# A change to a kernel

A Trainium2 kernel in Tile for eight cores. Each change is traced through the code before it is run; then its result is given, and at the end why.

## The inputs

From the reference program:

~~~python
D_MODEL = 1024
BATCH = 1
SEQ = 512
DEPTH = 1
GRID_W = 64
CTX_LEN = 256
D_MIX = D_MODEL
D_POOL = D_MIX // 2
POOL_WINDOWS = (2, 4, 8, 16)
POOL_GW = D_POOL // len(POOL_WINDOWS)
D_ATTN = D_MIX - D_POOL
NA_HEADS = 8
NA_HEAD_DIM = D_ATTN // NA_HEADS
NA_KH_MAX = 8
NA_KW = 16
D_IN = D_POOL + 3 * D_ATTN
PEER_HEADS = 8
PEER_NKEYS = 128
PEER_N_EXPERTS = PEER_NKEYS * PEER_NKEYS
PEER_TOPK = 16
PEER_DKEY = 256
PEER_TOKEN_BLOCK = 128
N_MOD = 6
EPS = 1e-6
kernel_name = 'hybrid_pool_natten_peer_dit_layer'
_drawn_inputs = setup_float32
def setup_float32(seed: int = 0) -> dict:
    key = jax.random.key(0)
    ks = jax.random.split(key, 18)
    f32 = jnp.float32
    D = D_MODEL
    def nrm(k, shape, s):
        return jax.random.normal(k, shape, f32) * s
    return {
        'x': nrm(ks[0], (BATCH, SEQ, D), 1.0),
        'c': nrm(ks[1], (BATCH, D), 1.0),
        'ctx': nrm(ks[2], (BATCH, CTX_LEN, D), 1.0),
        'c_ctx': nrm(ks[3], (D,), 1.0),
        'ada_w': nrm(ks[4], (DEPTH, D, N_MOD * D), 0.5 * D ** -0.5),
        'ada_b': nrm(ks[5], (DEPTH, N_MOD * D), 0.01),
        'norm1_g': 1.0 + nrm(ks[6], (DEPTH, D), 0.05),
        'w_in': nrm(ks[7], (DEPTH, D, D_IN), D ** -0.5),
        'pool_w': nrm(ks[8], (DEPTH, len(POOL_WINDOWS), POOL_GW, POOL_GW), POOL_GW ** -0.5),
        'pool_scale': 1.0 + nrm(ks[9], (DEPTH, D_POOL), 0.1),
        'na_rpb': nrm(ks[10], (DEPTH, NA_HEADS, 2 * NA_KH_MAX - 1, 2 * NA_KW - 1), 0.2),
        'w_out': nrm(ks[11], (DEPTH, D_MIX, D), D_MIX ** -0.5),
        'norm2_g': 1.0 + nrm(ks[12], (DEPTH, D), 0.05),
        'peer_wq': nrm(ks[13], (DEPTH, D, PEER_HEADS * PEER_DKEY), D ** -0.5),
        'peer_keys': nrm(ks[14], (DEPTH, PEER_HEADS, 2, PEER_NKEYS, PEER_DKEY // 2), (PEER_DKEY // 2) ** -0.5),
        'peer_u': nrm(ks[15], (DEPTH, PEER_N_EXPERTS, D), D ** -0.5),
        'peer_v': nrm(ks[16], (DEPTH, PEER_N_EXPERTS, D), 0.5),
        'final_g': 1.0 + nrm(ks[17], (D,), 0.05),
    }
def setup_float32(seed=0):
    import zlib
    import numpy as np
    out = dict(_drawn_inputs(seed))
    spreads = {}
    factors = {'ctx': 2.667, 'ada_b': 4.277, 'norm1_g': 4.156, 'na_rpb': 8.0, 'norm2_g': 2.827}
    for name, (base, spread) in spreads.items():
        noise = np.random.default_rng([zlib.crc32(name.encode()), seed]).standard_normal(out[name].shape)
        drawn = base * np.exp(spread * noise) if base else spread * noise
        out[name] = jnp.asarray(drawn.astype(out[name].dtype))
    for name, factor in factors.items():
        out[name] = (out[name] * factor).astype(out[name].dtype)
    return out
def setup_inputs():
    return {k: jnp.asarray(v).astype(jnp.bfloat16) for k, v in setup_float32(0).items()}
~~~

## The kernel

This version passes the check below. Parts that the changes do not touch are left out, as marked.

~~~python
import numpy as np
import ml_dtypes
import concourse.bass as bass
import concourse.tile as tile
from concourse import mybir
BF = mybir.dt.bfloat16
F32 = mybir.dt.float32
I32 = mybir.dt.int32
ACTF = mybir.ActivationFunctionType
ALU = mybir.AluOpType
AX = mybir.AxisListType
GROUPS = [list(range(8))]
EPS = 1e-6
NEG = -1.0e30
CORES = ("core_a", "core_b", "hbm")
CAND = [(0, 1, 16), (1, 1, 8), (2, 2, 5), (4, 4, 3), (8, 8, 1)]
NC_CAND = sum(n * m for _, n, m in CAND)
def input_shard_spec():
    return {
        "ada_w": (None, None, CORES),
        "ada_b": (None, CORES),
        "na_rpb": (None, CORES, None, None),
        "peer_wq": (None, None, CORES),
        "peer_keys": (None, CORES, None, None, None),
        "peer_u": (None, CORES, None),
        "peer_v": (None, CORES, None),
    }
def _perm():
    return np.array([r * 64 + wb * 8 + w for wb in range(8) for r in range(8) for w in range(8)])
def _pool_band():
    out = np.zeros((8, 512, 512), np.float32)
    for pid in range(8):
        w = (2, 4, 8, 16)[pid // 2]
        for t in range(512):
            lo, hi = max(t - w // 2, 0), min(t + w // 2, 512)
            out[pid, lo:hi, t] += 1.0 / (hi - lo)
            out[pid, t, t] -= 1.0
    return out[:, _perm(), :].astype(ml_dtypes.bfloat16)
def _masks():
    m = np.zeros((128, 3, 8, 32), np.float32)
    for v, (wb, jb) in enumerate(((0, 0), (16, 8), (48, 32))):
        for wr in range(16):
            w = wb + 15 - wr
            c0 = min(max(w - 8, 0), 48)
            for j in range(32):
                if not (c0 <= jb + j < c0 + 16):
                    for rr in range(8):
                        m[rr * 16 + wr, v, :, j] = NEG
    return m.reshape(128, 768).astype(ml_dtypes.bfloat16)
def _flip():
    f = np.zeros((128, 128), np.float32)
    for wb in range(2):
        for r in range(8):
            for w in range(8):
                f[(7 - r) * 16 + 15 - (wb * 8 + w), wb * 64 + r * 8 + w] = 1.0
    return f
def kernel(tc, ins, outs):
    nc = tc.nc
    out = outs[0]
    pid = nc.partition_id()
    eye = np.eye(128, dtype=np.float32)
    cblob = np.concatenate(
        [eye, _flip(), np.ones((128, 128), np.float32),
         np.tile(np.arange(128, dtype=np.float32), (128, 1))], axis=1).astype(ml_dtypes.bfloat16)
    c_cb = nc.inline_tensor(np.ascontiguousarray(cblob), name="cblob")
    code = [i * 16 + j for (i0, n, m) in CAND for i in range(i0, i0 + n) for j in range(m)]
    iblob = np.concatenate(
        [np.tile(np.arange(128), 2), np.array(code), np.arange(16) * 16, np.arange(16)]).astype(np.int32)
    NI = iblob.shape[0]
    c_ib = nc.inline_tensor(np.tile(iblob, (128, 1)), name="iblob")
    c_mask = nc.inline_tensor(_masks(), name="nmask")
    c_band = nc.inline_tensor(_pool_band(), name="pband")
    rpb_scr = nc.dram_tensor("rpb_scr", [15, 80], BF)
    x1_scr = nc.dram_tensor("x1_scr", [64, 1024], F32)
    rpb_scr2 = nc.dram_tensor("rpb_scr2", [16, 15, 48], BF)
    g2_scr = nc.dram_tensor("g2_scr", [1024], F32)
    import contextlib
    with contextlib.ExitStack() as es:
        per = es.enter_context(tc.sbuf_pool(name="per", bufs=1))
        psp = es.enter_context(tc.psum_pool(name="ps", bufs=8))
        def ps(dt=F32, shape=None):
            if shape is None:
                shape = [128, 512] if dt == F32 else [128, 1024]
            return psp.tile(shape, dt, name="psb", tag="psb")
        def pt(shape, dt, name, pool=None, **kw):
            return (pool or per).tile(shape, dt, name=name, **kw)
        cb = pt([128, 512], BF, "cb")
        ident, flip, ones, iota_bf = cb[:, 0:128], cb[:, 128:256], cb[:, 256:384], cb[:, 384:512]
        ib = pt([128, NI], I32, "ib")
        uT = pt([128, 8, 2048], BF, "uT")
        vs = pt([128, 16, 1024], BF, "vs")
        Mh = pt([128, 8, 256], BF, "Mh")
        mods = pt([128, 8, 12], F32, "mods")
        modv = mods[:].rearrange("p r (i c) -> p (r i) c", c=2)
        n1g = pt([128, 8], BF, "n1g")
        n2g = pt([128, 8], BF, "n2g")
        A1 = pt([128, 8], F32, "A1")
        A1c = pt([128, 8], F32, "A1c")
        A2 = pt([128, 8], F32, "A2")
# ... lines 100 to 108 stand in the diff
        p1 = tc.sbuf_pool(name="p1", bufs=1)
        with p1 as q1:
            cv = pt([128, 8, 2], BF, "cv", q1)
            xs = pt([128, 4, 1024], BF, "xs", q1)
            cs = pt([128, 2, 1024], BF, "cs", q1, tag="C")
            adaw = pt([128, 8, 768], BF, "adaw", q1, tag="A")
            adab = pt([128, 6], BF, "adab", q1)
            win = pt([128, 8, 4, 64], BF, "win", q1)
            xo = pt([64, 1024], BF, "xo", q1)
            bm = pt([128, 3, 8, 32], BF, "bm", q1)
            bs = pt([128, 8, 48], BF, "bs", q1)
            band = pt([128, 4, 512], BF, "band", q1, tag="D")
            wqs = pt([128, 8, 256], BF, "wqs", q1)
            keys = pt([128, 2, 128], BF, "keys", q1)
            wo = pt([128, 8, 1024], BF, "wo", q1)
            wop = pt([128, 4, 1024], BF, "wop", q1)
            pw = pt([128, 4, 128], BF, "pw", q1)
            psc = pt([128, 4], BF, "psc", q1)
            rp = pt([15, 80], BF, "rp", q1)
            nc.sync.dma_start(out=cb[:], in_=c_cb[:, :])
            nc.gpsimd.dma_start(out=cv[:, :, 0], in_=ins["c"][0].rearrange("(p k) -> p k", k=8))
            nc.gpsimd.dma_start(out=cv[:, :, 1], in_=ins["c_ctx"].rearrange("(p k) -> p k", k=8))
            xv = ins["x"][0].rearrange("(r a b w) d -> a b r w d", r=8, a=4, b=2)
            for t in range(4):
                for b in range(2):
                    nc.sync.dma_start(out=xs[64 * b:64 * b + 64, t, :], in_=xv[t, b])
            nc.sync.dma_start(out=cs[:], in_=ins["ctx"][0].rearrange("(t p) d -> p t d", p=128))
            for h in range(2):
                nc.scalar.dma_start(out=adaw[:, 4 * h:4 * h + 4, :], in_=ins["ada_w"][0].rearrange("(p k) n -> p k n", k=8)[:, 4 * h:4 * h + 4, :])
            nc.gpsimd.dma_start(out=adab[:], in_=ins["ada_b"][0].rearrange("(i p) -> p i", p=128))
            nc.gpsimd.dma_start(out=n1g[:], in_=ins["norm1_g"][0].rearrange("(k p) -> p k", p=128))
            for si, s in enumerate((1, 2, 0, 3)):
                nc.sync.dma_start(
                    out=win[:, :, si, :],
                    in_=ins["w_in"][0].rearrange("(k p) (s c) -> p k s c", p=128, s=4)[:, :, s, bass.ds(pid * 64, 64)])
            nc.vector.memset(rp[:], 0.0)
            nc.gpsimd.dma_start(out=rp[:, 24:55], in_=ins["na_rpb"][0, 0])
            nc.gpsimd.dma_start(out=rpb_scr[:, :], in_=rp[:])
            nc.gpsimd.dma_start(out=rpb_scr2[:, :, :], in_=bass.AP(rpb_scr, 8, [[1, 16], [80, 15], [1, 48]]))
            nc.gpsimd.dma_start(out=bs[:].rearrange("p i c -> p (i c)"), in_=bass.AP(rpb_scr2, 0, [[48, 8], [720, 16], [1, 384]]))
            nc.gpsimd.dma_start(out=bm[:], in_=c_mask[:, :].rearrange("p (v i j) -> p v i j", v=3, i=8))
            nc.sync.dma_start(out=band[:], in_=c_band[bass.ds(pid, 1), :, :].rearrange("o (a p) t -> p (o a) t", p=128))
            nc.sync.dma_start(out=xo[:], in_=ins["x"][0, bass.ds(pid * 64, 64), :])
            nc.sync.dma_start(out=wqs[:], in_=ins["peer_wq"][0].rearrange("(k p) n -> p k n", p=128))
            nc.gpsimd.dma_start(out=keys[:], in_=ins["peer_keys"][0, 0].rearrange("a n d -> n a d"))
            nc.gpsimd.dma_start(out=pw[:], in_=ins["pool_w"][0].rearrange("g c d -> c g d"))
            nc.gpsimd.dma_start(out=psc[:], in_=ins["pool_scale"][0].rearrange("(g d) -> d g", d=128))
            nc.gpsimd.dma_start(out=n2g[:], in_=ins["norm2_g"][0].rearrange("(k p) -> p k", p=128))
# ... lines 157 to 163 stand in the diff
                nc.sync.dma_start(out=ut[:], in_=ins["peer_u"][0, 256 * t:256 * t + 256, :].rearrange("(j p) d -> p j d", p=128))
                us.append(ut)
            for t in range(4):
                nc.sync.dma_start(out=vs[:, 4 * t:4 * t + 4, :], in_=ins["peer_v"][0, 512 * t:512 * t + 512, :].rearrange("(j p) d -> p j d", p=128))
            e = pt([128, 16], F32, "sil_e", q1)
            sl = pt([128, 8, 2], BF, "sl", q1)
            cvf = cv[:].rearrange("p k c -> p (k c)")
            nc.scalar.activation(e[:], cvf, ACTF.Exp, scale=-1.0)
            nc.vector.tensor_scalar(e[:], e[:], 1.0, None, op0=ALU.add)
            nc.vector.reciprocal(e[:], e[:])
            nc.vector.tensor_tensor(sl[:].rearrange("p k c -> p (k c)"), e[:], cvf, op=ALU.mult)
            mps = ps()
            for i in range(6):
                for k in range(8):
                    nc.tensor.matmul(mps[:, 2 * i:2 * i + 2], adaw[:, k, 128 * i:128 * i + 128], sl[:, k, :], start=(k == 0), stop=(k == 7))
            mym = pt([128, 6, 2], F32, "mym", q1)
            nc.vector.tensor_tensor(mym[:], mps[:, 0:12].rearrange("p (i c) -> p i c", c=2),
                                    adab[:].unsqueeze(2).to_broadcast([128, 6, 2]), op=ALU.add)
            with tc.collective(replica_groups=GROUPS, shared_outs=[mods[:]], sems=1) as cc:
                inc = cc.remote_dma_broadcast_einops(mods[:], mym[:].rearrange("p i c -> p (i c)"), remote_sem=cc.sems[0], repeat="R p f -> S p R f")
                cc.wait_inc(cc.sems[0], inc, acquire=[mods[:]])
            xnT = pt([128, 8, 768], BF, "xnT", q1)
            ssq = pt([128, 6], F32, "ssq", q1)
            rst = pt([128, 6], F32, "rst", q1)
            for t in range(6):
                src = xs[:, t, :] if t < 4 else cs[:, t - 4, :]
                jk = q1.tile([128, 1024], BF, name="jk", tag="jk", bufs=1)
                if t % 2 == 0:
                    nc.scalar.activation(jk[:], src, ACTF.Square, accum_out=ssq[:, t:t + 1])
                else:
                    nc.vector.scalar_tensor_tensor(jk[:], src, 1.0, src, op0=ALU.mult, op1=ALU.mult, accum_out=ssq[:, t:t + 1])
            for t in range(6):
                src = xs[:, t, :] if t < 4 else cs[:, t - 4, :]
                lnv = q1.tile([128, 1], F32, name="lnv", tag="lnv", bufs=6)
                nc.scalar.activation(lnv[:], ssq[:, t:t + 1], ACTF.Ln, scale=1.0 / 1024, bias=epsb[:])
                nc.scalar.activation(rst[:, t:t + 1], lnv[:], ACTF.Exp, scale=-0.5)
                xn = q1.tile([128, 1024], BF, name="xn", tag="xn", bufs=2)
                nc.vector.tensor_scalar(xn[:], src, rst[:, t:t + 1], None, op0=ALU.mult)
                tp = ps(BF)
                for k in range(8):
                    nc.tensor.transpose(tp[:, 128 * k:128 * k + 128], xn[:, 128 * k:128 * k + 128], ident)
                dst = xnT[:, :, 128 * t:128 * t + 128]
                tpv = tp[:].rearrange("p (k t) -> p k t", k=8)
                if t % 2 == 0:
                    nc.scalar.copy(dst, tpv)
                else:
                    nc.vector.tensor_copy(dst, tpv)
            for m, (dst, gn, sci, col) in enumerate(((A1, n1g, 1, 0), (A1c, n1g, 1, 1), (A2, n2g, 4, 0))):
                nc.vector.scalar_tensor_tensor(dst[:], modv[:, 8 * sci:8 * sci + 8, col], 1.0, gn[:], op0=ALU.add, op1=ALU.mult)
            hT = pt([128, 8, 768], BF, "hT", q1, tag="A")
            for k in range(8):
                nc.vector.tensor_scalar(hT[:, k, 0:512], xnT[:, k, 0:512], A1[:, k:k + 1], modv[:, k, 0:1], op0=ALU.mult, op1=ALU.add)
                nc.vector.tensor_scalar(hT[:, k, 512:768], xnT[:, k, 512:768], A1c[:, k:k + 1], modv[:, k, 1:2], op0=ALU.mult, op1=ALU.add)
            qT = pt([64, 512], BF, "qT", q1)
            kT = pt([64, 768], BF, "kT", q1)
            qk = ps()
            for k in range(8):
                nc.tensor.matmul(qk[:], win[:, k, 0:2, :].rearrange("p s c -> p (s c)"), hT[:, k, 0:512], start=(k == 0), stop=(k == 7))
            nc.scalar.mul(qT[:], qk[0:64, :], 0.125)
            nc.vector.tensor_copy(kT[:, 0:512], qk[64:128, :])
            kc = ps()
            for k in range(8):
                nc.tensor.matmul(kc[0:64, 0:256], win[:, k, 1, :], hT[:, k, 512:768], start=(k == 0), stop=(k == 7))
            nc.scalar.copy(kT[:, 512:768], kc[0:64, 0:256])
            vsb = pt([128, 9, 64], BF, "vsb", q1)
            pwin = pt([128, 4, 64], BF, "pwin", q1)
            for ch in range(9):
                o = ps()
                pool_too = ch < 7 and ch % 2 == 0
                c0 = 64 if not pool_too else 0
                t0 = 64 * ch if ch < 7 else 512 + 128 * (ch - 7)
                for k in range(8):
                    nc.tensor.matmul(o[:, c0:128], hT[:, k, t0:t0 + 128], win[:, k, 2:4, :].rearrange("p s c -> p (s c)")[:, c0:128], start=(k == 0), stop=(k == 7))
                if pool_too:
                    nc.vector.tensor_copy(pwin[:, ch // 2, :], o[:, 0:64])
                nc.scalar.copy(vsb[:, ch, :], o[:, 64:128])
            catT = pt([128, 512], BF, "catT", q1)
            bp = pt([128, 3, 4, 8, 8], BF, "bp", q1)
            for v in range(3):
                nc.vector.tensor_tensor(bp[:, v], bs[:, :, 16 - 8 * v:48 - 8 * v].rearrange("p i (c j) -> p c i j", c=4), bm[:, v].rearrange("p i (c j) -> p c i j", c=4), op=ALU.add)
            for a in range(4):
# ... lines 245 to 247 left out
                sp = ps()
                nc.tensor.matmul(sp[:, 0:256], lq, kT[:, 64 * jb:64 * jb + 256], start=True, stop=False)
                nc.tensor.matmul(sp[:, 0:256], flip, bp[:, v].rearrange("p c i j -> p (c i j)"), start=False, stop=True)
                nc.tensor.matmul(sp[:, 256:512], lq, kT[:, 512:768], start=True, stop=True)
                nmx = q1.tile([128, 1], F32, name="nmx", tag="nmx", bufs=4)
                nc.vector.tensor_reduce(nmx[:], sp[:], AX.X, ALU.max, negate=True)
                pe = q1.tile([128, 512], BF, name="pe", tag="pe", bufs=2)
                rs = q1.tile([128, 1], F32, name="rs", tag="rs", bufs=4)
                nc.scalar.activation(pe[:], sp[:], ACTF.Exp, bias=nmx[:], accum_out=rs[:])
                nc.vector.reciprocal(rs[:], rs[:])
                nc.vector.tensor_scalar(pe[:], pe[:], rs[:], None, op0=ALU.mult)
                tp = ps(BF)
                for c4 in range(4):
                    nc.tensor.transpose(tp[:, 128 * c4:128 * c4 + 128], pe[:, 128 * c4:128 * c4 + 128], ident)
                pT = q1.tile([128, 512], BF, name="pT", tag="pT", bufs=2)
                nc.scalar.copy(pT[:], tp[:, 0:512])
                ot = ps()
# ... lines 265 to 269 left out
            pl = ps()
            for b in range(4):
                nc.tensor.matmul(pl[64:128, :], pwin[:, b, :], band[:, b, :], start=(b == 0), stop=(b == 3))
            nc.scalar.copy(catT[64:128, :], pl[64:128, :])
            tpw = ps(BF)
            for g in range(4):
                nc.tensor.transpose(tpw[:, 128 * g:128 * g + 128], pw[:, g, :], ident)
            pwT = pt([128, 4, 128], BF, "pwT", q1)
            nc.vector.tensor_tensor(pwT[:], tpw[:, 0:512].rearrange("p (g c) -> p g c", g=4),
                                    psc[:].unsqueeze(2).to_broadcast([128, 4, 128]), op=ALU.mult)
            for r in range(8):
                g, hh = divmod(r, 2)
                for n in range(2):
                    mp = ps()
                    nc.tensor.matmul(mp[64:128, :], pwT[:, g, 64 * hh:64 * hh + 64], wop[:, g, 512 * n:512 * n + 512], start=True, stop=True)
                    if n == 0:
                        nc.scalar.copy(wo[64:128, r, 512 * n:512 * n + 512], mp[64:128, :])
                    else:
                        nc.vector.tensor_copy(wo[64:128, r, 512 * n:512 * n + 512], mp[64:128, :])
            xoT = pt([128, 8, 64], F32, "xoT", q1)
            tpo = ps(BF)
            for k in range(8):
                nc.tensor.transpose(tpo[:, 64 * k:64 * k + 64], xo[:, 128 * k:128 * k + 128], ident[0:64, 0:64])
            nc.vector.tensor_copy(xoT[:].rearrange("p k l -> p (k l)"), tpo[:, 0:512])
            tk = ps(BF)
            kyT = pt([128, 2, 128], BF, "kyT", q1)
            for a in range(2):
                nc.tensor.transpose(tk[:, 128 * a:128 * a + 128], keys[:, a, :], ident)
            nc.scalar.copy(kyT[:].rearrange("p a n -> p (a n)"), tk[:, 0:256])
            wqT = pt([128, 2, 8, 128], BF, "wqT", q1, tag="C")
            for a in range(2):
                tw = ps(BF)
                for k in range(8):
                    nc.tensor.transpose(tw[:, 128 * k:128 * k + 128], wqs[:, k, 128 * a:128 * a + 128], ident)
                nc.scalar.copy(wqT[:, a].rearrange("p k d -> p (k d)"), tw[:])
            for k2 in range(4):
                mp = ps()
                for kk in range(2):
                    for a in range(2):
                        nc.tensor.matmul(mp[:, 256 * kk + 128 * a:256 * kk + 128 * a + 128], wqT[:, a, 2 * k2 + kk, :], kyT[:, a, :], start=True, stop=True)
                nc.vector.tensor_copy(Mh[:, 2 * k2:2 * k2 + 2, :].rearrange("p k n -> p (k n)"), mp[:])
            call = pt([128, 8, 64], BF, "call", q1)
            with tc.collective(replica_groups=GROUPS, shared_outs=[call[:]], sems=1) as cc:
                inc = cc.remote_dma_broadcast_einops(call[:], catT[:].rearrange("p (s l) -> p s l", s=8), remote_sem=cc.sems[0], rearrange="R p S f -> S p R f")
                cc.wait_inc(cc.sems[0], inc, acquire=[call[:]])
            xp = ps()
            for k in range(8):
                for r in range(8):
                    nc.tensor.matmul(xp[:, 64 * k:64 * k + 64], wo[:, r, 128 * k:128 * k + 128], call[:, r, :], start=(r == 0), stop=(r == 7))
            for k in range(8):
                nc.vector.scalar_tensor_tensor(x1T[:, k, :], xp[:, 64 * k:64 * k + 64], modv[:, 16 + k, 0:1], xoT[:, k, :], op0=ALU.mult, op1=ALU.add)
            sq = pt([128, 8, 64], BF, "sq", q1)
            nc.scalar.activation(sq[:], x1T[:], ACTF.Square)
            sm = ps()
            for k in range(8):
                nc.tensor.matmul(sm[:, 0:64], ones, sq[:, k, :], start=(k == 0), stop=(k == 7))
            rr = pt([128, 64], F32, "rr", q1)
            nc.scalar.activation(rr[:], sm[:, 0:64], ACTF.Ln, scale=1.0 / 1024, bias=epsb[:])
            nc.scalar.activation(rr[:], rr[:], ACTF.Exp, scale=-0.5)
            xr = pt([128, 8, 64], F32, "xr", q1)
            nc.vector.tensor_tensor(xr[:], x1T[:], rr[:].unsqueeze(1).to_broadcast([128, 8, 64]), op=ALU.mult)
            for k in range(8):
                nc.vector.tensor_scalar(h2T[:, k, :], xr[:, k, :], A2[:, k:k + 1], modv[:, 24 + k, 0:1], op0=ALU.mult, op1=ALU.add)
            with tc.collective(replica_groups=GROUPS, shared_outs=[h2all[:]], sems=1) as cc:
                inc = cc.remote_dma_broadcast_einops(h2all[:].rearrange("p k (r l) -> p k r l", r=8), h2T[:], remote_sem=cc.sems[0], repeat="R p k l -> S p k R l")
                cc.wait_inc(cc.sems[0], inc, acquire=[h2all[:]])
            for j in range(16):
                tu = ps(BF)
                for k in range(8):
                    nc.tensor.transpose(tu[:, 128 * k:128 * k + 128], us[j // 2][:, j % 2, 128 * k:128 * k + 128], ident)
                dst = uT[:, :, 128 * j:128 * j + 128]
                if j % 2 == 0:
                    nc.scalar.copy(dst, tu[:].rearrange("p (k e) -> p k e", k=8))
                else:
                    nc.vector.tensor_copy(dst, tu[:].rearrange("p (k e) -> p k e", k=8))
            idf = pt([128, 128], F32, "idf", q1)
            nc.vector.tensor_copy(idf[:], ident)
            x1r = pt([64, 1024], F32, "x1r", q1, tag="D")
            for n in range(2):
                tx = ps()
                for k in range(4):
# ... lines 351 to 484 stand in the diff
~~~

## The check

Each version is built for the chip and then run in the instruction-level simulator with its race detector on. The run must end, and the outputs must be finite and agree with the reference within bounds. A version can fail by a data race, a semaphore race, a deadlock, NaN or inf, wrong values, a read of memory that it has not written, or a refusal by the build. The simulator fills memory that was never written with NaN and refuses most reads of bytes that still belong to an earlier tile. Tile gives a tile its slot at its first write; tiles of one tag take their slots in the order in which the code first writes them, while other ready work may be reordered; a deadlock over slots is found when the kernel is built.

## Change 1, to the kernel above

~~~diff
--- before.py
+++ after.py
@@ -100,9 +100,6 @@
         x1T = pt([128, 8, 64], F32, "x1T")
         h2T = pt([128, 8, 64], BF, "h2T")
         h2all = pt([128, 8, 512], BF, "h2all")
-        x1f = pt([128, 512], F32, "x1f")
-        g2b = pt([128, 512], F32, "g2b")
-        fgb = pt([128, 512], BF, "fgb")
         epsb = pt([128, 1], F32, "epsb")
         nc.vector.memset(epsb[:], EPS)
         up = es.enter_context(tc.sbuf_pool(name="up", bufs=2))
@@ -157,7 +154,6 @@
             nc.sync.dma_start(out=wop[:], in_=ins["w_out"][0, 0:512, :].rearrange("(g p) d -> p g d", p=128))
             nc.sync.dma_start(out=wo[0:64], in_=ins["w_out"][0, 512:1024, :].rearrange("(r p) d -> p r d", p=64))
             nc.sync.dma_start(out=ib[:], in_=c_ib[:, :])
-            nc.gpsimd.dma_start(out=fgb[:], in_=bass.AP(ins["final_g"], 0, [[0, 64], [512, 2], [1, 512]]))
             us = []
             for t in range(8):
                 ut = up.tile([128, 2, 1024], BF, name="ut", tag="ut", bufs=3)
@@ -351,134 +347,168 @@
                     nc.tensor.transpose(tx[0:64, 128 * k:128 * k + 128], x1T[:, 4 * n + k, :], idf[:])
                 nc.vector.tensor_copy(x1r[:, 512 * n:512 * n + 512], tx[0:64, :])
             nc.sync.dma_start(out=x1_scr[:, :], in_=x1r[:])
-            for q in range(4):
-                nc.sync.dma_start(out=x1f[32 * q:32 * q + 32, :], in_=bass.AP(x1_scr, 1024 * q, [[4096, 16], [512, 2], [1, 512]]))
             g2t = pt([128, 8], F32, "g2t", q1)
             nc.vector.tensor_copy(g2t[:], modv[:, 40:48, 0])
             nc.sync.dma_start(out=g2_scr[:].rearrange("(k p) -> p k", p=128), in_=g2t[:])
-            nc.sync.dma_start(out=g2b[:], in_=bass.AP(g2_scr, 0, [[0, 64], [512, 2], [1, 512]]))
         with tc.sbuf_pool(name="p2", bufs=1, reuse_waits="tile") as q2:
             GA = pt([128, 16, 4, 128], BF, "GA", q2)
+            x1f = pt([32, 4, 512], F32, "x1f", q2)
+            g2b = pt([32, 512], F32, "g2b", q2)
+            fgb = pt([32, 512], BF, "fgb", q2)
+            for q in range(4):
+                nc.sync.dma_start(out=x1f[:, q, :], in_=bass.AP(x1_scr, 1024 * q, [[4096, 16], [512, 2], [1, 512]]))
+            nc.sync.dma_start(out=g2b[:], in_=bass.AP(g2_scr, 0, [[0, 16], [512, 2], [1, 512]]))
+            nc.gpsimd.dma_start(out=fgb[:], in_=bass.AP(ins["final_g"], 0, [[0, 16], [512, 2], [1, 512]]))
+            c_pair = nc.inline_tensor(np.kron(np.eye(16), np.ones((2, 2))).astype(np.float32), name="cpair")
+            prm = pt([32, 32], F32, "prm", q2)
+            nc.sync.dma_start(out=prm[:], in_=c_pair[:, :])
             T1 = pt([128, 4, 2, 16], F32, "T1", q2)
             cand = pt([128, 4, NC_CAND], F32, "cand", q2)
             TV = pt([128, 4, 16], F32, "TV", q2)
             pk = pt([128, 4, 3, 16], BF, "pk", q2)
             gx = pt([16, 4, 3, 8, 16], BF, "gx", q2)
-            for q in range(4):
-                sp = ps()
-                for k in range(8):
-                    nc.tensor.matmul(sp[:, 0:256], h2all[:, k, q::4], Mh[:, k, :], start=(k == 0), stop=(k == 7))
-                S = q2.tile([128, 256], F32, name="S", tag="S", bufs=2)
-                nc.vector.scalar_tensor_tensor(S[:].bitcast(I32), sp[:, 0:256].bitcast(I32), -128, ib[:, 0:256], op0=ALU.bitwise_and, op1=ALU.bitwise_or)
-                S2 = q2.tile([128, 256], F32, name="S2", tag="S2", bufs=2)
-                for a in range(2):
-                    sl_ = slice(128 * a, 128 * a + 128)
-                    nc.vector.max(T1[:, q, a, 0:8], S[:, sl_])
-                    nc.vector.match_replace(S2[:, sl_], T1[:, q, a, 0:8], S[:, sl_], NEG)
-                    nc.vector.max(T1[:, q, a, 8:16], S2[:, sl_])
-                o = 0
-                for (i0, n, m) in CAND:
-                    nc.vector.tensor_tensor(
-                        cand[:, q, o:o + n * m].rearrange("p (i j) -> p i j", j=m),
-                        T1[:, q, 0, i0:i0 + n].unsqueeze(2).to_broadcast([128, n, m]),
-                        T1[:, q, 1, 0:m].unsqueeze(1).to_broadcast([128, n, m]), op=ALU.add)
-                    o += n * m
-                cq = cand[:, q, :]
-                nc.vector.scalar_tensor_tensor(cq.bitcast(I32), cq.bitcast(I32), -256, ib[:, 256:256 + NC_CAND], op0=ALU.bitwise_and, op1=ALU.bitwise_or)
-                nc.vector.max(TV[:, q, 0:8], cq)
-                C2 = q2.tile([128, NC_CAND], F32, name="C2", tag="C2", bufs=2)
-                nc.vector.match_replace(C2[:], TV[:, q, 0:8], cq, NEG)
-                nc.vector.max(TV[:, q, 8:16], C2[:])
-            gd = pt([128, 4, 16], F32, "gd", q2)
-            gs = pt([128, 4], F32, "gs", q2)
-            nc.vector.tensor_tensor(gd[:], TV[:], TV[:, :, 0:1].to_broadcast([128, 4, 16]), op=ALU.subtract)
-            nc.scalar.activation(gd[:], gd[:], ACTF.Exp)
-            nc.vector.tensor_reduce(gs[:], gd[:], AX.X, ALU.add)
-            nc.vector.reciprocal(gs[:], gs[:])
-            nc.vector.tensor_tensor(pk[:, :, 2, :], gd[:], gs[:].unsqueeze(2).to_broadcast([128, 4, 16]), op=ALU.mult)
-            io = 256 + NC_CAND
-            for a in range(2):
-                ij = q2.tile([128, 4, 16], I32, name="ij", tag="ij", bufs=2)
-                nc.vector.tensor_scalar(ij[:], TV[:].bitcast(I32), 0xF0 if a == 0 else 0x0F, None, op0=ALU.bitwise_and)
-                ix = q2.tile([128, 4, 16], I32, name="ix", tag="ix", bufs=2)
-                nc.vector.tensor_scalar(ix[:], T1[:, :, a, :].bitcast(I32), 0x7F, None, op0=ALU.bitwise_and)
-                eq = q2.tile([128, 4, 16, 16], BF, name="eq", tag="eq", bufs=2)
-                cst = ib[:, io + 16 * a:io + 16 * a + 16]
-                for q in range(4):
-                    nc.vector.tensor_tensor(eq[:, q], ij[:, q].unsqueeze(2).to_broadcast([128, 16, 16]),
-                                            cst.unsqueeze(1).to_broadcast([128, 16, 16]), op=ALU.is_equal)
-                    nc.vector.tensor_tensor(eq[:, q], eq[:, q], ix[:, q].unsqueeze(1).to_broadcast([128, 16, 16]), op=ALU.mult)
-                with nc.allow_low_precision(reason="one nonzero term, an integer below 128"):
-                    nc.vector.tensor_reduce(pk[:, :, a, :], eq[:], AX.X, ALU.add)
-            with tc.collective(replica_groups=GROUPS, shared_outs=[gx[:]], sems=1) as cc:
-                inc = cc.remote_dma_broadcast_einops(gx[:].rearrange("l q a r k -> l (q a) r k"), pk[:].rearrange("p q a k -> p (q a) k"), remote_sem=cc.sems[0], rearrange="R (S l) g k -> S l g R k")
-                cc.wait_inc(cc.sems[0], inc, acquire=[gx[:]])
-            pr = ps(BF)
-            for a in range(3):
-                for q in range(4):
-                    nc.tensor.transpose(pr[:, (a * 4 + q) * 16:(a * 4 + q) * 16 + 16], gx[:, q, a].rearrange("l r k -> l (r k)"), ident[0:16, 0:16])
-            pair = pt([128, 3, 64], F32, "pair", q2)
-            nc.vector.tensor_copy(pair[:].rearrange("p a t -> p (a t)"), pr[:, 0:192])
-            for j in range(16):
+            def u_tile(j):
                 ap_ = ps()
                 for k in range(8):
                     nc.tensor.matmul(ap_[:], uT[:, k, 128 * j:128 * j + 128], h2all[:, k, :], start=(k == 0), stop=(k == 7))
                 nc.scalar.activation(GA[:, j], ap_[:].rearrange("p (m q) -> p q m", q=4), ACTF.Gelu)
-            yacc = pt([128, 512], BF, "yacc", q2)
-            for q in range(4):
-                GS = q2.tile([128, 8, 16, 16], BF, name="GS", tag="GS", bufs=2)
-                for t4 in range(4):
-                    gp = ps()
-                    for tt in range(4):
-                        t = 16 * q + 4 * t4 + tt
-                        o2 = q2.tile([128, 128], BF, name="o2", tag="o2", bufs=8)
-                        o1 = q2.tile([128, 128], BF, name="o1", tag="o1", bufs=8)
-                        nc.vector.tensor_scalar(o2[:], iota_bf, pair[:, 1, t:t + 1], None, op0=ALU.is_equal)
-                        nc.vector.tensor_scalar(o1[:], iota_bf, pair[:, 0, t:t + 1], pair[:, 2, t:t + 1], op0=ALU.is_equal, op1=ALU.mult)
-                        nc.tensor.matmul(gp[:, 128 * tt:128 * tt + 128], o2[:], o1[:], start=True, stop=True)
-                    nc.scalar.copy(GS[:, :, :, 4 * t4:4 * t4 + 4].rearrange("p s j l -> p l (s j)"),
-                                   gp[:].rearrange("p (l f) -> p l f", l=4))
+            GSs, Wts = {}, {}
+            def g_group(q, t4):
+                if t4 == 0:
+                    GSs[q] = q2.tile([128, 8, 16, 16], BF, name="GS", tag="GS", bufs=2)
+                GS = GSs[q]
+                gp = ps()
+                for tt in range(4):
+                    t = 16 * q + 4 * t4 + tt
+                    o2 = q2.tile([128, 128], BF, name="o2", tag="o2", bufs=8)
+                    o1 = q2.tile([128, 128], BF, name="o1", tag="o1", bufs=8)
+                    nc.vector.tensor_scalar(o2[:], iota_bf, pair[:, 1, t:t + 1], None, op0=ALU.is_equal)
+                    nc.vector.tensor_scalar(o1[:], iota_bf, pair[:, 0, t:t + 1], pair[:, 2, t:t + 1], op0=ALU.is_equal, op1=ALU.mult)
+                    nc.tensor.matmul(gp[:, 128 * tt:128 * tt + 128], o2[:], o1[:], start=True, stop=True)
+                nc.scalar.copy(GS[:, :, :, 4 * t4:4 * t4 + 4].rearrange("p s j l -> p l (s j)"),
+                               gp[:].rearrange("p (l f) -> p l f", l=4))
+            def g_send(q):
+                GS = GSs[q]
                 GR = q2.tile([128, 8, 16, 16], BF, name="GR", tag="GR", bufs=2)
                 with tc.collective(replica_groups=GROUPS, shared_outs=[GR[:]], sems=1) as cc:
                     inc = cc.remote_dma_broadcast_einops(GR[:].rearrange("p r j l -> p r (j l)"), GS[:].rearrange("p s j l -> p s (j l)"), remote_sem=cc.sems[0], rearrange="R p S f -> S p R f")
                     cc.wait_inc(cc.sems[0], inc, acquire=[GR[:]])
                 Wt = q2.tile([128, 16, 8, 16], BF, name="Wt", tag="Wt", bufs=2)
-                for j4 in range(4):
-                    js = slice(4 * j4, 4 * j4 + 4)
-                    for j in range(4 * j4, 4 * j4 + 4):
-                        nc.vector.tensor_tensor(Wt[:, j], GR[:, :, j, :], GA[:, j, q].rearrange("p (r l) -> p r l", r=8), op=ALU.mult)
-                pa = q2.tile([128, 1024], BF, name="pa", tag="pa", bufs=2)
-                vp = [ps(), ps()]
+                Wts[q] = Wt
                 for j in range(16):
+                    nc.vector.tensor_tensor(Wt[:, j], GR[:, :, j, :], GA[:, j, q].rearrange("p (r l) -> p r l", r=8), op=ALU.mult)
+            def v_tile(q, n, vp):
+                for j in range(16):
+                    nc.tensor.matmul(vp[:], Wts[q][:, j].rearrange("p r l -> p (r l)"), vs[:, j, 512 * n:512 * n + 512], start=(j == 0), stop=(j == 15))
+            yos = {}
+            def v_post(q, pa):
+                ya_ = q2.tile([32, 512], BF, name="yacc", tag="yacc", bufs=2)
+                with tc.collective(replica_groups=GROUPS, shared_outs=[ya_[:]], shared_ins=[pa[:]], sems=1) as cc:
+                    inc = cc.remote_dma_broadcast_einops(ya_[:], pa[:].rearrange("p (h f) -> p h f", h=2), remote_sem=cc.sems[0], reduce="R (S l) h f -> S (l h) f", op=ALU.add)
+                    cc.wait_inc(cc.sems[0], inc, acquire=[ya_[:]], acquire_for_writing=[pa[:]])
+                y = q2.tile([32, 512], F32, name="y", tag="y", bufs=2)
+                nc.vector.tensor_tensor(y[:], ya_[:], g2b[:], op=ALU.mult)
+                nc.vector.tensor_tensor(y[:], y[:], x1f[:, q, :], op=ALU.add)
+                yj = q2.tile([32, 512], BF, name="yj", tag="yj", bufs=2)
+                ss = q2.tile([32, 1], F32, name="ss", tag="ss", bufs=2)
+                nc.vector.scalar_tensor_tensor(yj[:], y[:], 1.0, y[:], op0=ALU.mult, op1=ALU.mult, accum_out=ss[:])
+                sps = ps()
+                nc.tensor.matmul(sps[0:32, 0:1], prm[:], ss[:], start=True, stop=True)
+                rf = q2.tile([32, 1], F32, name="rf", tag="rf", bufs=2)
+                nc.scalar.activation(rf[:], sps[0:32, 0:1], ACTF.Ln, scale=1.0 / 1024, bias=epsb[0:32])
+                nc.scalar.activation(rf[:], rf[:], ACTF.Exp, scale=-0.5)
+                yo = q2.tile([32, 512], BF, name="yo", tag="yo", bufs=2)
+                nc.vector.scalar_tensor_tensor(yo[:], y[:], rf[:], fgb[:], op0=ALU.mult, op1=ALU.mult)
+                ya = q2.tile([32, 8, 512], BF, name="ya", tag="ya", bufs=2)
+                with tc.collective(replica_groups=GROUPS, shared_outs=[ya[:]], sems=1) as cc:
+                    inc = cc.remote_dma_broadcast_einops(ya[:], yo[:], remote_sem=cc.sems[0], repeat="R p f -> S p R f")
+                    cc.wait_inc(cc.sems[0], inc, acquire=[ya[:]])
+                for h in range(2):
+                    (nc.sync, nc.scalar)[h].dma_start(out=ov[q, :, h], in_=ya[h:32:2])
+            ov = out[0].rearrange("(r l q) (h f) -> q l h r f", r=8, q=4, h=2)
+            PEO = {mybir.EngineType.PE}
+            with tc.manual_schedule(engines=PEO):
+                for q in range(4):
+                    sp = ps()
+                    for k in range(8):
+                        nc.tensor.matmul(sp[:, 0:256], h2all[:, k, q::4], Mh[:, k, :], start=(k == 0), stop=(k == 7))
+                    S = q2.tile([128, 256], F32, name="S", tag="S", bufs=2)
+                    nc.vector.scalar_tensor_tensor(S[:].bitcast(I32), sp[:, 0:256].bitcast(I32), -128, ib[:, 0:256], op0=ALU.bitwise_and, op1=ALU.bitwise_or)
+                    S2 = q2.tile([128, 256], F32, name="S2", tag="S2", bufs=2)
+                    for a in range(2):
+                        sl_ = slice(128 * a, 128 * a + 128)
+                        nc.vector.max(T1[:, q, a, 0:8], S[:, sl_])
+                        nc.vector.match_replace(S2[:, sl_], T1[:, q, a, 0:8], S[:, sl_], NEG)
+                        nc.vector.max(T1[:, q, a, 8:16], S2[:, sl_])
+                    o = 0
+                    for (i0, n, m) in CAND:
+                        nc.vector.tensor_tensor(
+                            cand[:, q, o:o + n * m].rearrange("p (i j) -> p i j", j=m),
+                            T1[:, q, 0, i0:i0 + n].unsqueeze(2).to_broadcast([128, n, m]),
+                            T1[:, q, 1, 0:m].unsqueeze(1).to_broadcast([128, n, m]), op=ALU.add)
+                        o += n * m
+                    cq = cand[:, q, :]
+                    nc.vector.scalar_tensor_tensor(cq.bitcast(I32), cq.bitcast(I32), -256, ib[:, 256:256 + NC_CAND], op0=ALU.bitwise_and, op1=ALU.bitwise_or)
+                    nc.vector.max(TV[:, q, 0:8], cq)
+                    C2 = q2.tile([128, NC_CAND], F32, name="C2", tag="C2", bufs=2)
+                    nc.vector.match_replace(C2[:], TV[:, q, 0:8], cq, NEG)
+                    nc.vector.max(TV[:, q, 8:16], C2[:])
+                for j in range(7):
+                    u_tile(j)
+                gd = pt([128, 4, 16], F32, "gd", q2)
+                gs = pt([128, 4], F32, "gs", q2)
+                nc.vector.tensor_tensor(gd[:], TV[:], TV[:, :, 0:1].to_broadcast([128, 4, 16]), op=ALU.subtract)
+                nc.scalar.activation(gd[:], gd[:], ACTF.Exp)
+                nc.vector.tensor_reduce(gs[:], gd[:], AX.X, ALU.add)
+                nc.vector.reciprocal(gs[:], gs[:])
+                nc.vector.tensor_tensor(pk[:, :, 2, :], gd[:], gs[:].unsqueeze(2).to_broadcast([128, 4, 16]), op=ALU.mult)
+                io = 256 + NC_CAND
+                for a in range(2):
+                    ij = q2.tile([128, 4, 16], I32, name="ij", tag="ij", bufs=2)
+                    nc.vector.tensor_scalar(ij[:], TV[:].bitcast(I32), 0xF0 if a == 0 else 0x0F, None, op0=ALU.bitwise_and)
+                    ix = q2.tile([128, 4, 16], I32, name="ix", tag="ix", bufs=2)
+                    nc.vector.tensor_scalar(ix[:], T1[:, :, a, :].bitcast(I32), 0x7F, None, op0=ALU.bitwise_and)
+                    eq = q2.tile([128, 4, 16, 16], BF, name="eq", tag="eq", bufs=2)
+                    cst = ib[:, io + 16 * a:io + 16 * a + 16]
+                    for q in range(4):
+                        nc.vector.tensor_tensor(eq[:, q], ij[:, q].unsqueeze(2).to_broadcast([128, 16, 16]),
+                                                cst.unsqueeze(1).to_broadcast([128, 16, 16]), op=ALU.is_equal)
+                        nc.vector.tensor_tensor(eq[:, q], eq[:, q], ix[:, q].unsqueeze(1).to_broadcast([128, 16, 16]), op=ALU.mult)
+                    with nc.allow_low_precision(reason="one nonzero term, an integer below 128"):
+                        nc.vector.tensor_reduce(pk[:, :, a, :], eq[:], AX.X, ALU.add)
+                with tc.collective(replica_groups=GROUPS, shared_outs=[gx[:]], sems=1) as cc:
+                    inc = cc.remote_dma_broadcast_einops(gx[:].rearrange("l q a r k -> l (q a) r k"), pk[:].rearrange("p q a k -> p (q a) k"), remote_sem=cc.sems[0], rearrange="R (S l) g k -> S l g R k")
+                    cc.wait_inc(cc.sems[0], inc, acquire=[gx[:]])
+                pr = ps(BF)
+                for a in range(3):
+                    for q in range(4):
+                        nc.tensor.transpose(pr[:, (a * 4 + q) * 16:(a * 4 + q) * 16 + 16], gx[:, q, a].rearrange("l r k -> l (r k)"), ident[0:16, 0:16])
+                pair = pt([128, 3, 64], F32, "pair", q2)
+                nc.vector.tensor_copy(pair[:].rearrange("p a t -> p (a t)"), pr[:, 0:192])
+                gg = [(q, t4) for q in range(4) for t4 in range(4)]
+                def gnext(n):
+                    for _ in range(n):
+                        q, t4 = gg.pop(0)
+                        g_group(q, t4)
+                        if t4 == 3:
+                            g_send(q)
+                u_tile(7)
+                u_tile(8)
+                for j in range(9, 16):
+                    gnext(1)
+                    u_tile(j)
+                for q in range(4):
+                    pa = q2.tile([128, 1024], BF, name="pa", tag="pa", bufs=2)
+                    vp = [ps(), ps()]
                     for n in range(2):
-                        nc.tensor.matmul(vp[n][:], Wt[:, j].rearrange("p r l -> p (r l)"), vs[:, j, 512 * n:512 * n + 512], start=(j == 0), stop=(j == 15))
-                nc.scalar.copy(pa[:, 0:512], vp[0][:])
-                nc.vector.tensor_copy(pa[:, 512:1024], vp[1][:])
-                rsd = yacc[32 * q:32 * q + 32, :]
-                with tc.collective(replica_groups=GROUPS, shared_outs=[rsd], shared_ins=[pa[:]], sems=1) as cc:
-                    inc = cc.remote_dma_broadcast_einops(rsd, pa[:].rearrange("p (h f) -> p h f", h=2), remote_sem=cc.sems[0], reduce="R (S l) h f -> S (l h) f", op=ALU.add)
-                    cc.wait_inc(cc.sems[0], inc, acquire=[rsd], acquire_for_writing=[pa[:]])
-            y = pt([128, 512], F32, "y", q2)
-            nc.vector.tensor_tensor(y[:], yacc[:], g2b[:], op=ALU.mult)
-            nc.vector.tensor_tensor(y[:], y[:], x1f[:], op=ALU.add)
-            yj = pt([128, 512], BF, "yj", q2)
-            ss = pt([128, 1], F32, "ss", q2)
-            nc.scalar.activation(yj[:], y[:], ACTF.Square, accum_out=ss[:])
-            c_pair = nc.inline_tensor(np.kron(np.eye(64), np.ones((2, 2))).astype(np.float32), name="cpair")
-            prm = pt([128, 128], F32, "prm", q2)
-            nc.sync.dma_start(out=prm[:], in_=c_pair[:, :])
-            sps = ps()
-            nc.tensor.matmul(sps[:, 0:1], prm[:], ss[:], start=True, stop=True)
-            rf = pt([128, 1], F32, "rf", q2)
-            nc.scalar.activation(rf[:], sps[:, 0:1], ACTF.Ln, scale=1.0 / 1024, bias=epsb[:])
-            nc.scalar.activation(rf[:], rf[:], ACTF.Exp, scale=-0.5)
-            yo = pt([128, 512], BF, "yo", q2)
-            nc.vector.scalar_tensor_tensor(yo[:], y[:], rf[:], fgb[:], op0=ALU.mult, op1=ALU.mult)
-            ya = pt([128, 8, 512], BF, "ya", q2)
-            with tc.collective(replica_groups=GROUPS, shared_outs=[ya[:]], sems=1) as cc:
-                inc = cc.remote_dma_broadcast_einops(ya[:], yo[:], remote_sem=cc.sems[0], repeat="R p f -> S p R f")
-                cc.wait_inc(cc.sems[0], inc, acquire=[ya[:]])
-            ov = out[0].rearrange("(r l q) (h f) -> q l h r f", r=8, q=4, h=2)
-            for q in range(4):
-                for h in range(2):
-                    nc.sync.dma_start(out=ov[q, :, h], in_=ya[32 * q + h:32 * q + 32:2])
+                        v_tile(q, n, vp[n])
+                        if gg:
+                            gnext(min(len(gg), 3))
+                        if n == 0:
+                            nc.scalar.copy(pa[:, 0:512], vp[0][:])
+                        else:
+                            nc.vector.tensor_copy(pa[:, 512:1024], vp[1][:])
+                        if n == 0 and q > 0:
+                            v_post(q - 1, pas)
+                    pas = pa
+                v_post(3, pas)
~~~

### Trace

1. The hunks in order.
   - Hunk 1 (lines 100-108): `x1f`, `g2b` and `fgb` leave pool `per`, freeing 2048 + 2048 + 1024 bytes per partition.
   - Hunk 2 (line 157): the load of `fgb` leaves p1.
   - Hunk 3, top: the loads of `x1f` (four) and `g2b` leave p1. In p2 come `x1f` [32,4,512], `g2b` [32,512], `fgb` [32,512] and `prm` [32,32].
   - Hunk 3, helpers: `u_tile` (writes `GA[:, j]`), `g_group` (tags `GS` 2, `o1`/`o2` 8, one psb tile), `g_send` (`GR` 2, `Wt` 2, one collective), `v_tile` and `v_post` (`yacc`, `y`, `yj`, `ss`, `rf`, `yo`, `ya`, all 2; two collectives and two stores).
   - Hunk 3, order: scores, `u_tile` 0-6, gating, `gx` collective, `pair`, `u_tile` 7-8, then `gnext(1)` and `u_tile(j)` for j = 9..15, then `v_tile` with the remaining groups and `v_post`. All under `tc.manual_schedule(engines=PEO)`.

2. The moved loads. `x1f[:, q, :]` takes AP offset 1024*q with `[[4096, 16], [512, 2], [1, 512]]`: row 2l+h is half h of token 4l+q, 32 rows of 512. The `x1_scr` store from `x1r` and the `g2_scr` store stand earlier in the code than these loads, so the producer precedes the reader. `g2b` and `fgb` use 16 repeats of two halves, 32 rows. Shapes agree.

3. Does p2 fit? In `per`: `cb` 1024, `ib` 342*4 = 1368, `uT` 32768, `vs` 32768, `Mh` 4096, `h2all` 8192, `x1T` 2048, `h2T` 1024 and small tiles make roughly 82 KiB. `ut` takes 3*4 KiB. In p2: `GA` 16, `x1f` 8, `GS`, `GR`, `Wt` 8 each, `ya` 16, `eq` 4, `pa` 4, `y` 4, `gx` 3, the rest about 20; near 100 KiB. The sum of about 194 KiB is under the roughly 208 KiB usable that the Trainium skill's SBUF page gives, by more than 5 KiB.

4. `v_post` operands. `reduce="R (S l) h f -> S (l h) f"` turns `pa` [128,2,512] into 32 rows, the shape of `ya_`. `prm` is `kron(eye(16), ones(2,2))`, 32 by 32, so `sps[0:32, 0:1]` sums the two halves of each token. `bias=epsb[0:32]` is [32,1]. `ya[h:32:2]` is [16,8,512] and `ov[q, :, h]` is (l, r, f) = [16,8,512]. `ov` is assigned before `v_post` is called, and `pair` before `g_group` is called. These close.

5. Order of the groups. `gg` holds (0,0), (0,1), ... (3,3). The loop is
   `for j in range(9, 16):` / `gnext(1)` / `u_tile(j)`.
   - j=9: group (0,0), then `u_tile(9)`.
   - j=10: (0,1), then `u_tile(10)`.
   - j=11: (0,2), then `u_tile(11)`.
   - j=12: (0,3); here `if t4 == 3: g_send(q)` fires, so `g_send(0)` is traced before `u_tile(12)`.
   - j=13, 14, 15: (1,0), (1,1), (1,2), each followed by its `u_tile`.

   At q=0, n=0 of the last loop come (1,3) with `g_send(1)`, (2,0), (2,1); at n=1 (2,2), (2,3) with `g_send(2)`, (3,0). At q=1, n=0 come (3,1) to (3,3) with `g_send(3)`.

6. What does `g_send(0)` read at that point? Its body ends
   `for j in range(16):` / `nc.vector.tensor_tensor(Wt[:, j], GR[:, :, j, :], GA[:, j, q]...)`.
   All sixteen j are traced there. The writer of `GA[:, j]` is only `nc.scalar.activation(GA[:, j], ap_[:]..., ACTF.Gelu)` in `u_tile(j)`. Tiles traced so far: 0-6, 7, 8, 9, 10, 11. `GA[:, 12]` to `GA[:, 15]` have no writer yet. Can another line fill them? `GA` is named only in its allocation, in `u_tile` and in `g_send`; no memset exists. So the reads for j = 12..15 have no producer before them in the code.

7. Does the scheduler order the reads after the later writes? Tile draws dependencies from the history of accesses in traced order. A read traced before a write gives a write-after-read edge: the Gelu of `u_tile(12)` waits for the read of `GA[:, 12, 0]`, never the other way round. `manual_schedule(engines=PEO)` pins the PE only, and keeps `u_tile(12)`'s matmuls after group (0,3). Hence on every schedule DVE reads 4 tiles * 4 * 128 * 2 = 4096 bytes per partition (bytes 12288 to 16383 of `GA`) before their first write.

8. What do those bytes hold? `GA` is the first tile of p2, opened after p1 is left, so its bytes are either an earlier tile's, such as `xs`, or not written. Either way they are not values of this `GA`. The check refuses a read of bytes that still belong to an earlier tile, and bytes never written are NaN.

9. `g_send(1)` to `g_send(3)` come after `u_tile(15)`, so their reads are covered. Only the q=0 send is at fault.

10. Might a deadlock at build come before that read?
   - `Wt` of q=3 needs the slot of `Wt` of q=1, whose last reader is `v_tile(1, 1)`, traced later than `g_send(3)`. On the PE that `v_tile` stands behind the `sps` matmul of `v_post(0)`, which needs DVE work traced after `Wt` of q=3. DVE is not pinned, so the `v_post(0)` operations, being ready, may go ahead; the cycle does not close.
   - `Wt` of q=2 needs `v_tile(0, 1)`, which is earlier on the PE. `GS` of q=2 needs only the send of q=0, and `GS` of q=3 the send of q=1.
   - `pa` of q=2 needs `v_post(0)`, traced at q=1.
   - The late Gelu for j=12 waits on the read of step 6, which waits on the collective of `GR` for q=0. That collective needs the four groups of q=0, all before `u_tile(12)` on the PE. No loop arises.
   - PSUM: `vp[1]` is first written after the interleaved `gp` tiles, but a slot is taken at first write, so it does not hold one early. Each `gp`, `ap_` and `sps` is emptied by ACT or DVE work that depends on nothing later on the PE.

11. Engine legality of the rest. `scalar_tensor_tensor` with `accum_out` reads SBUF `y` twice, in the same quadrant, with an fp32 `ss`. The `sps` matmul takes fp32 `prm` and `ss`, with output in PSUM. The second store queue, `nc.scalar`, is HWDGE; the two stores write disjoint halves. Nothing fails there.

12. Weighing. The certain fault is the read of `GA[:, 12:16, 0]` by `g_send(0)`, traced before `u_tile(12)` to `u_tile(15)`. It holds on every schedule, needs no timing and is met in the first send. Should the read be let through, `Wt` of q=0 would carry stale or NaN data into the result, but the read itself comes first. No earlier build failure or deadlock emerged. The forecast is a read of memory that this tile has not written.

Verdict before the run: it reads memory that it has not written, or goes out of bounds (chance of passing: 4 in 100).

### Result

The version read memory that it had not written, or went out of bounds.

~~~text
concourse.bass_interp.WorkerFailure: Worker process crashed during simulation: 1 (exit code 1), 2 (exit code 1), 3 (exit code 1), 4 (exit code 1), 5 (exit code 1), 6 (exit code 1), 7 (exit code 1), 8 (exit code 1)
Worker 1 raised RuntimeError: Attempt to read data for sbuf tensor GA_1020 (id: 104) accessed memory that's potentially conflicting with
- hT_372 (line 86, id: 70)
- wqT_686 (line 86, id: 96)
~~~

## Trying a fix

Step 6 found the fault: `g_send(0)` multiplies `GA[:, 12]` to `GA[:, 15]` before `u_tile` writes them. The message's `GA_1020` (id 104) is that tile; its unwritten bytes still belong to `hT_372` (id 70) and `wqT_686` (id 96). The repair here is to delay these products.

~~~diff
--- before.py
+++ after.py
@@ -373,5 +373,5 @@
                     nc.tensor.matmul(ap_[:], uT[:, k, 128 * j:128 * j + 128], h2all[:, k, :], start=(k == 0), stop=(k == 7))
                 nc.scalar.activation(GA[:, j], ap_[:].rearrange("p (m q) -> p q m", q=4), ACTF.Gelu)
-            GSs, Wts = {}, {}
+            GSs, GRs, Wts = {}, {}, {}
             def g_group(q, t4):
                 if t4 == 0:
@@ -394,4 +394,7 @@
                     inc = cc.remote_dma_broadcast_einops(GR[:].rearrange("p r j l -> p r (j l)"), GS[:].rearrange("p s j l -> p s (j l)"), remote_sem=cc.sems[0], rearrange="R p S f -> S p R f")
                     cc.wait_inc(cc.sems[0], inc, acquire=[GR[:]])
+                GRs[q] = GR
+            def w_mul(q):
+                GR = GRs[q]
                 Wt = q2.tile([128, 16, 8, 16], BF, name="Wt", tag="Wt", bufs=2)
                 Wts[q] = Wt
@@ -493,4 +496,6 @@
                         if t4 == 3:
                             g_send(q)
+                            if q > 0:
+                                w_mul(q)
                 u_tile(7)
                 u_tile(8)
@@ -498,4 +503,5 @@
                     gnext(1)
                     u_tile(j)
+                w_mul(0)
                 for q in range(4):
                     pa = q2.tile([128, 1024], BF, name="pa", tag="pa", bufs=2)
~~~

The exchange of `GR` for q=0 stays between the `u_tile` calls, while its sixteen products are traced after `u_tile(15)`, so every part of `GA` has a writer first. No tile is added. `GR` of q=2 reuses the slot of q=0 only after `w_mul(0)`, which precedes it. The remaining risk is a fault in the `v_post` collectives or the moved loads that the early crash hid. Chance of passing: 77 in 100.

The patched version passed the check.

The run confirms the cause, and that no later fault stood behind the read; the patched version was not run on a chip. The patch cures the fault: each product now follows the Gelu that it reads. All sixteen products of q=0 are traced after `u_tile(15)`, though those for j=0 to 11 already had their writers earlier, so the change's early place in the traced order is given up for them; since VectorE is not pinned, the scheduler may still issue them once `GR` and their Gelus are ready. The early exchange stays.

## Why change 1 failed

A read must be traced after the write that it needs: Tile orders accesses as traced, so a later Gelu can only be held behind the read, never the read behind it. In the passing kernel the loop of all sixteen Gelus stood before the multiplies.

The check itself refuses a read of an earlier tile's bytes. By the code, a chip would be harmed too: VectorE would multiply leftover bytes into `Wt`, giving wrong results (not run).

The trace in hindsight. Steps 5 and 6 decided it.

Step 7 is false in "4 tiles * 4 * 128 * 2 = 4096 bytes per partition": the read is `GA[:, j, q]` at q=0, so 128 * 2 = 256 bytes for each j and 1024 for four, at the start of each 1024-byte part. 4096 is the size of the four unwritten parts.

Step 8 left open whose bytes these were and offered `xs` as an example; the message settled it otherwise.

Step 10's finding that no build deadlock comes first is settled, since the simulator ran; the patched version also ran to its end.

To carry over. When a loop is interleaved with its consumers, list at the first consumer call which trips of the producer are already traced, and compare that with every index the consumer reads; Tile cannot make a read wait for a write traced after it.
